# Hyena plus RG-LRU block: input-projection prefetch depth and the PSUM tags of the first pass over x

A Trainium2 kernel in Tile, reviewed for correctness before it was run.

## The reference

~~~python
import math
import jax, jax.numpy as jnp
from jax import lax
import numpy as np
D_MODEL = 1024
BATCH = 1
SEQ = 4096
DEPTH = 1
D_HYENA = 768
D_LRU = 768
D_MIX = D_HYENA + D_LRU
N_HYENA_GROUPS = 12
N_LRU_HEADS = 12
LRU_HEAD_DIM = D_LRU // N_LRU_HEADS
D_IN = 4 * D_HYENA + 2 * D_LRU
HYENA_SHORT_CONV = 3
LRU_CONV = 4
FILTER_EMB_DIM = 33
FILTER_BANDS = (FILTER_EMB_DIM - 1) // 2
FILTER_HIDDEN = 64
FILTER_TARGET = 1e-2
FAST_DECAY_PCT = 0.3
SLOW_DECAY_PCT = 1.5
MIN_DECAY = math.log(FILTER_TARGET) / FAST_DECAY_PCT
MAX_DECAY = math.log(FILTER_TARGET) / SLOW_DECAY_PCT
LRU_C = 8.0
EPS = 1e-6
kernel_name = "hymba_hyena_rglru_bidir_block"
def _rmsnorm(x, g):
    xf = x.astype(jnp.float32)
    y = xf * lax.rsqrt(jnp.mean(xf * xf, axis=-1, keepdims=True) + EPS)
    return (y * g.astype(jnp.float32)).astype(x.dtype)
def _dwconv(u, w, b, pad_lo, pad_hi):
    L = u.shape[1]
    up = jnp.pad(u, ((0, 0), (pad_lo, pad_hi), (0, 0)))
    y = b
    for k in range(w.shape[0]):
        y = y + up[:, k:k + L, :] * w[k]
    return y
def _hyena_filter(L, w1, b1, f1, w2, b2, f2, w3, b3, f3, w4):
    f32 = jnp.float32
    t = jnp.linspace(0.0, 1.0, L, dtype=f32)[:, None]
    w = (2.0 * math.pi / L) * jnp.arange(L, dtype=f32)[:, None]
    f = jnp.linspace(1e-4, FILTER_BANDS - 1, FILTER_BANDS, dtype=f32)[None, :]
    z = jnp.concatenate([t, jnp.cos(w * f), -jnp.sin(w * f)], axis=-1)
    h = jnp.sin(f1.astype(f32) * (z @ w1.astype(f32) + b1.astype(f32)))
    h = jnp.sin(f2.astype(f32) * (h @ w2.astype(f32) + b2.astype(f32)))
    h = jnp.sin(f3.astype(f32) * (h @ w3.astype(f32) + b3.astype(f32)))
    h = h @ w4.astype(f32)
    deltas = jnp.linspace(MIN_DECAY, MAX_DECAY, D_HYENA, dtype=f32)
    window = jnp.exp(-t * jnp.abs(deltas)[None, :])
    h_fwd = h[:, :D_HYENA] * window
    h_bwd = h[:, D_HYENA:] * window
    k = jnp.concatenate([h_fwd, jnp.zeros((1, D_HYENA), f32), h_bwd[:0:-1]], axis=0)
    return k / (jnp.sum(jnp.abs(k), axis=0, keepdims=True) + EPS)
def _fft_conv(u, k):
    L = u.shape[1]
    U = jnp.fft.rfft(u, n=2 * L, axis=1)
    K = jnp.fft.rfft(k, n=2 * L, axis=0)
    return jnp.fft.irfft(U * K[None], n=2 * L, axis=1)[:, :L]
def _lin_comb(c1, c2):
    a1, b1 = c1
    a2, b2 = c2
    return a1 * a2, a2 * b1 + b2
def _rglru_dir(xb, wa, ba, wx, bx, lam):
    B, L, _ = xb.shape
    xh = xb.reshape(B, L, N_LRU_HEADS, LRU_HEAD_DIM)
    r = jax.nn.sigmoid(jnp.einsum('blhi,hij->blhj', xh, wa).reshape(B, L, D_LRU) + ba)
    i = jax.nn.sigmoid(jnp.einsum('blhi,hij->blhj', xh, wx).reshape(B, L, D_LRU) + bx)
    log_a = -LRU_C * r * jax.nn.softplus(-lam)
    a = jnp.exp(log_a)
    mult = jnp.sqrt(-jnp.expm1(2.0 * log_a))
    mult = mult.at[:, 0].set(1.0)
    _, h = lax.associative_scan(_lin_comb, (a, mult * (i * xb)), axis=1)
    return h
def setup_inputs(seed: int = 0) -> dict:
    key = jax.random.key(seed)
    ks = iter(jax.random.split(key, 40))
    f32 = jnp.float32
    def nrm(shape, scale):
        return jax.random.normal(next(ks), shape, f32) * scale
    x = jax.random.normal(next(ks), (BATCH, SEQ, D_MODEL), f32)
    a_c = jax.random.uniform(next(ks), (DEPTH, 2, D_LRU), f32, 0.9, 0.999)
    a_base = a_c ** (1.0 / LRU_C)
    lru_lam = jnp.log(a_base) - jnp.log1p(-a_base)
    return {
        "x": x,
        "norm_g": 1.0 + nrm((DEPTH, D_MODEL), 0.02),
        "w_in": nrm((DEPTH, D_MODEL, D_IN), D_MODEL ** -0.5),
        "hy_conv_w": nrm((DEPTH, HYENA_SHORT_CONV, 3 * D_HYENA), HYENA_SHORT_CONV ** -0.5),
        "hy_conv_b": nrm((DEPTH, 3 * D_HYENA), 0.02),
        "flt_w1": nrm((DEPTH, FILTER_EMB_DIM, FILTER_HIDDEN), FILTER_EMB_DIM ** -0.5),
        "flt_b1": nrm((DEPTH, FILTER_HIDDEN), 0.02),
        "flt_f1": 1.0 + nrm((DEPTH, FILTER_HIDDEN), 0.02),
        "flt_w2": nrm((DEPTH, FILTER_HIDDEN, FILTER_HIDDEN), FILTER_HIDDEN ** -0.5),
        "flt_b2": nrm((DEPTH, FILTER_HIDDEN), 0.02),
        "flt_f2": 1.0 + nrm((DEPTH, FILTER_HIDDEN), 0.02),
        "flt_w3": nrm((DEPTH, FILTER_HIDDEN, FILTER_HIDDEN), FILTER_HIDDEN ** -0.5),
        "flt_b3": nrm((DEPTH, FILTER_HIDDEN), 0.02),
        "flt_f3": 1.0 + nrm((DEPTH, FILTER_HIDDEN), 0.02),
        "flt_w4": nrm((DEPTH, FILTER_HIDDEN, 2 * D_HYENA), FILTER_HIDDEN ** -0.5),
        "hy_skip": nrm((DEPTH, D_HYENA), 0.5),
        "lru_conv_w": nrm((DEPTH, LRU_CONV, D_LRU), LRU_CONV ** -0.5),
        "lru_conv_b": nrm((DEPTH, D_LRU), 0.02),
        "lru_wa": nrm((DEPTH, 2, N_LRU_HEADS, LRU_HEAD_DIM, LRU_HEAD_DIM), LRU_HEAD_DIM ** -0.5),
        "lru_ba": nrm((DEPTH, 2, D_LRU), 0.02),
        "lru_wx": nrm((DEPTH, 2, N_LRU_HEADS, LRU_HEAD_DIM, LRU_HEAD_DIM), LRU_HEAD_DIM ** -0.5),
        "lru_bx": nrm((DEPTH, 2, D_LRU), 0.02),
        "lru_lam": lru_lam,
        "hy_out_g": 1.0 + nrm((DEPTH, D_HYENA), 0.02),
        "lru_out_g": 1.0 + nrm((DEPTH, D_LRU), 0.02),
        "w_out": nrm((DEPTH, D_MIX, D_MODEL), D_MIX ** -0.5),
        "final_g": 1.0 + nrm((D_MODEL,), 0.02),
    }
def reference(x, norm_g, w_in, hy_conv_w, hy_conv_b, flt_w1, flt_b1, flt_f1,
              flt_w2, flt_b2, flt_f2, flt_w3, flt_b3, flt_f3, flt_w4, hy_skip,
              lru_conv_w, lru_conv_b, lru_wa, lru_ba, lru_wx, lru_bx, lru_lam,
              hy_out_g, lru_out_g, w_out, final_g):
    f32 = jnp.float32
    L = x.shape[1]
    for l in range(DEPTH):
        xn = _rmsnorm(x, norm_g[l])
        proj = jnp.einsum('bld,de->ble', xn, w_in[l]).astype(f32)
        o = 0
        hy_in = proj[..., o:o + 3 * D_HYENA]; o += 3 * D_HYENA
        hy_gate = proj[..., o:o + D_HYENA]; o += D_HYENA
        lru_in = proj[..., o:o + D_LRU]; o += D_LRU
        lru_gate = proj[..., o:o + D_LRU]
        hy = _dwconv(hy_in, hy_conv_w[l].astype(f32), hy_conv_b[l].astype(f32), 1, 1)
        v = hy[..., :D_HYENA]
        x0 = hy[..., D_HYENA:2 * D_HYENA]
        x1 = hy[..., 2 * D_HYENA:]
        kfilt = _hyena_filter(L, flt_w1[l], flt_b1[l], flt_f1[l], flt_w2[l], flt_b2[l],
                              flt_f2[l], flt_w3[l], flt_b3[l], flt_f3[l], flt_w4[l])
        u = v * x1
        y_hy = x0 * (_fft_conv(u, kfilt) + hy_skip[l].astype(f32) * u)
        xb = _dwconv(lru_in, lru_conv_w[l].astype(f32), lru_conv_b[l].astype(f32), 1, 2)
        h_f = _rglru_dir(xb, lru_wa[l, 0].astype(f32), lru_ba[l, 0].astype(f32),
                         lru_wx[l, 0].astype(f32), lru_bx[l, 0].astype(f32),
                         lru_lam[l, 0].astype(f32))
        h_b = _rglru_dir(xb[:, ::-1], lru_wa[l, 1].astype(f32), lru_ba[l, 1].astype(f32),
                         lru_wx[l, 1].astype(f32), lru_bx[l, 1].astype(f32),
                         lru_lam[l, 1].astype(f32))[:, ::-1]
        y_lru = h_f + h_b
        y_cat = jnp.concatenate([
            _rmsnorm(y_hy, hy_out_g[l]) * jax.nn.silu(hy_gate),
            _rmsnorm(y_lru, lru_out_g[l]) * jax.nn.silu(lru_gate)], axis=-1)
        y = jnp.einsum('ble,ed->bld', y_cat.astype(x.dtype), w_out[l])
        x = x + y.astype(x.dtype)
    return _rmsnorm(x, final_g)
_drawn_inputs = setup_inputs
def setup_inputs(seed=0):
    import zlib
    import numpy as np
    out = dict(_drawn_inputs(seed))
    spreads = {}
    factors = {'norm_g': 3.19,
     'hy_conv_b': 4.44,
     'flt_b1': 8.0,
     'flt_f1': 8.0,
     'flt_b2': 8.0,
     'flt_f2': 8.0,
     'flt_b3': 8.0,
     'flt_f3': 64.0,
     'lru_ba': 25.488,
     'lru_bx': 23.331,
     'hy_out_g': 35.928,
     'lru_out_g': 33.237,
     'final_g': 7.85}
    for name, (base, spread) in spreads.items():
        noise = np.random.default_rng([zlib.crc32(name.encode()), seed]).standard_normal(out[name].shape)
        drawn = base * np.exp(spread * noise) if base else spread * noise
        out[name] = __import__('jax').numpy.asarray(drawn.astype(out[name].dtype))
    for name, factor in factors.items():
        out[name] = (out[name] * factor).astype(out[name].dtype)
    return out
~~~

## The kernel before

This version deadlocked:

~~~text
DeadlockException: Deadlock detected!
Tile xt_1134 (needed by I-1139, InstDMACopy from kernel.py::188) is waiting for a slot of tag 'xt' (without tag= or offset=, a tile's tag is its name) of pool 'xp' (bufs=4); all of that tag's slots are held by xt_683, xt_684, xt_685, xt_686.
Tile raw_895 (needed by I-896, InstTensorCopy from kernel.py::246) is waiting for a slot of tag 'raw' (without tag= or offset=, a tile's tag is its name) of pool 'xpool' (bufs=2); all of that tag's slots are held by raw_804, raw_860.
Tile x_748 (needed by I-749, InstActivation from kernel.py::203) is waiting for a slot of tag 'x' (without tag= or offset=, a tile's tag is its name) of pool 'xpool' (bufs=12); all of that tag's slots are held by x_237, x_246, x_255, x_264, x_273, x_282, x_291, x_300, x_712, x_721, x_730, x_739.
Tile mm_770 (needed by I-771, InstMatmult from kernel.py::200) is waiting for a slot of tag 'mm' (without tag= or offset=, a tile's tag is its name) of pool 'psa' (bufs=3); all of that tag's slots are held by mm_743, mm_752, mm_761.
Tile w_4756 (needed by I-4757, InstTensorCopy from kernel.py::219) is waiting for a slot of tag 'w' (without tag= or offset=, a tile's tag is its name) of pool 'main' (bufs=10); all of that tag's slots are held by w_306, w_311, w_316, w_321, w_326, w_331, w_336, w_341, w_4746, w_4751.
[cut]
~~~

~~~python
import itertools
import math
from contextlib import ExitStack
import numpy as np
import concourse.bass as bass
import concourse.tile as tile
from concourse import mybir
from concourse.masks import make_identity
from concourse._compat import with_exitstack
F32 = mybir.dt.float32
F32R = mybir.dt.float32r
AF = mybir.ActivationFunctionType
ALU = mybir.AluOpType
PSUM = bass.MemoryType.PSUM
DRAM = bass.MemoryType.DRAM
P = 128
L = 4096
D = 1024
C = 768
CB = C // P
KT = D // P
TC = 512
NCH = L // TC
NX = 12
S3 = 0.85
AHEAD = 7
EPS = 1e-6
TWO_PI = 2.0 * math.pi
CW1 = 6.28125
CW2 = float(np.float32(np.floor((TWO_PI - CW1) * 2.0 ** 22) / 2.0 ** 22))
CW3 = float(np.float32(TWO_PI - CW1 - CW2))
MAGIC = 1.5 * 2.0 ** 23
PI_LO = 3.1415925
def shape_constants():
    f = np.float32
    t = np.linspace(0.0, 1.0, L, dtype=f)
    w = f(2.0 * math.pi / L) * np.arange(L, dtype=f)
    bands = np.linspace(1e-4, 15, 16, dtype=f)
    ang = (w[:, None] * bands[None, :]).astype(f).astype(np.float64)
    z = np.concatenate([t[:, None], np.cos(ang), -np.sin(ang)], 1).astype(f)
    zf = np.zeros((P, L), f)
    zf[:33] = z.T
    zf[64:97, 1:] = z[:0:-1].T
    tn = np.zeros((P, 64), f)
    tn[:64] = -t.reshape(64, 64)
    trev = np.ones(L, f)
    trev[1:] = t[:0:-1]
    tn[64:] = -trev.reshape(64, 64)
    lo, hi = math.log(1e-2) / 0.3, math.log(1e-2) / 1.5
    absd = np.abs(np.linspace(lo, hi, C, dtype=f))[None, :]
    pp = np.arange(128)[:, None].astype(np.float64)
    k1 = np.arange(64)[None, :].astype(np.float64)
    fa = np.zeros((128, 128))
    fa[:, :64] = np.cos(TWO_PI * pp * k1 / 128)
    fa[:, 64:] = -np.sin(TWO_PI * pp * k1 / 128)
    fa[:, 64] = np.cos(math.pi * pp[:, 0])
    j = np.arange(64)
    tb = np.zeros((128, 65, 128))
    ib = np.zeros((128, 65, 128))
    for k in range(65):
        th = TWO_PI * ((j[:, None] * (k + 128 * j[None, :])) % 8192) / 8192
        c, s = np.cos(th), np.sin(th)
        if k == 0 or k == 64:
            r = 0 if k == 0 else 64
            tb[r:r + 64, k, :64] = c
            tb[r:r + 64, k, 64:] = -s
        else:
            tb[:64, k, :64] = c
            tb[:64, k, 64:] = -s
            tb[64:, k, :64] = s
            tb[64:, k, 64:] = c
        wre = np.concatenate([c.T, s.T], 1)
        wim = np.concatenate([-s.T, c.T], 1)
        if k == 0:
            wre[:, 64:] = 0
            wim[:, 64:] = 0
        if k == 64:
            wre = np.concatenate([np.zeros((64, 64)), c.T], 1)
            wim = np.concatenate([np.zeros((64, 64)), -s.T], 1)
        ib[:64, k], ib[64:, k] = wre, wim
    p64 = np.arange(64)[None, :].astype(np.float64)
    kk = np.arange(64)[:, None].astype(np.float64)
    fi = np.zeros((128, 64))
    fi[:64] = 2 * np.cos(TWO_PI * kk * p64 / 128) / 8192
    fi[0] = 1.0 / 8192
    fi[64:] = -2 * np.sin(TWO_PI * kk * p64 / 128) / 8192
    fi[64] = np.cos(math.pi * p64[0]) / 8192
    return dict(c_zf=zf, c_tn=tn, c_absd=absd.astype(f), c_fa=fa.astype(f), c_tb=tb.astype(f),
                c_ib=ib.astype(f), c_fi=fi.astype(f))
@with_exitstack
def tile_hymba_block(ctx: ExitStack, tc: tile.TileContext, a: dict, out: bass.AP, dbg=None):
    nc = tc.nc
    dram = ctx.enter_context(tc.tile_pool(name="dram", bufs=1, space=DRAM))
    cst = ctx.enter_context(tc.tile_pool(name="cst", bufs=1))
    xs = [[dram.tile([P, 2, TC], F32, name=f"xs{n}_{kt}") for kt in range(KT)] for n in range(NCH)]
    xb_d = [dram.tile([P, L], F32, name=f"xbd{b}") for b in range(CB)]
    ut_d = dram.tile([L, C], F32, name="utd")
    x0_d = [dram.tile([P, L], F32, name=f"x0d{b}") for b in range(CB)]
    y_d = [[dram.tile([P, L], F32, name=f"yd{r}_{b}") for b in range(CB)] for r in range(2)]
    yf_d = [dram.tile([P, L], F32, name=f"yfd{b}") for b in range(CB)]
    s_d = [dram.tile([2, CB, P, TC], F32, name=f"sd{n}") for n in range(NCH)]
    ef_d = dram.tile([2, 64, 64, C], F32, name="efd")
    eu_d = dram.tile([2, 64, 64, C], F32, name="eud")
    ey_d = dram.tile([2, 64, 64, C], F32, name="eyd")
    ident = cst.tile([P, P], F32, name="ident")
    make_identity(nc, ident)
    ones = cst.tile([P, 1], F32, name="ones")
    nc.vector.memset(ones, 1.0)
    epsb = cst.tile([P, 1], F32, name="epsb")
    nc.vector.memset(epsb, EPS)
    rn = cst.tile([P, CB], F32, name="rn")
    main = ctx.enter_context(tc.tile_pool(name="main", bufs=1))
    psctx = ExitStack()
    pcfg = dict(pool=psctx.enter_context(tc.tile_pool(name="psa", bufs=1, space=PSUM)), mm=3, aux=2)
    right = ExitStack()
    xpool = right.enter_context(tc.tile_pool(name="xpool", bufs=1, side="right"))
    NW = 10
    def mm_ps():
        return pcfg["pool"].tile([P, TC], F32, name="mm", bufs=pcfg["mm"])
    def aux_ps():
        return pcfg["pool"].tile([P, 2, 512], F32, name="aux", bufs=pcfg["aux"])
    blocks = lambda ap: ap.rearrange("(b c) -> b c", c=P)
    rows2 = lambda ap: ap.rearrange("d (b c) -> (d b) c", c=P)
    groups = [
        [("ng", blocks(a["norm_g"][0]), 8), ("lcw", rows2(a["lru_conv_w"][0]), 24), ("lcb", blocks(a["lru_conv_b"][0]), 6),
         ("hcw", rows2(a["hy_conv_w"][0]), 54), ("hcb", blocks(a["hy_conv_b"][0]), 18)],
        [("ba", rows2(a["lru_ba"][0]), 12), ("bx", rows2(a["lru_bx"][0]), 12), ("lam", rows2(a["lru_lam"][0]), 12),
         ("hog", blocks(a["hy_out_g"][0]), 6), ("log", blocks(a["lru_out_g"][0]), 6)]
        + [(n, a["flt_" + n], 1) for n in ("b1", "f1", "b2", "f2", "b3", "f3")],
    ]
    par = {}
    def load_params(gi, eng):
        rows = cst.tile([P, P], F32, name="rows", bufs=2)
        nc.vector.memset(rows, 0.0)
        cols = cst.tile([P, P], F32, name=f"cols{gi}")
        r0 = 0
        for name, src, n in groups[gi]:
            w = src.shape[-1]
            for q in range(0, P, w):
                eng.dma_start(rows[r0:r0 + n, q:q + w], src)
            par[name] = (cols, r0)
            r0 += n
        ps = aux_ps()[:, 0, 0:P]
        nc.tensor.transpose(ps, rows, ident)
        nc.vector.tensor_copy(cols, ps)
    def prm(name, i):
        t, c0 = par[name]
        return t[:, c0 + i:c0 + i + 1]
    half_b = cst.tile([P, 24], F32, name="half_b")
    sp4 = cst.tile([P, 12], F32, name="sp4")
    nsp4 = cst.tile([P, 12], F32, name="nsp4")
    fb = cst.tile([P, 3], F32, name="fb")
    def derived_params():
        nc.vector.tensor_scalar(half_b, par["ba"][0][:, 0:24], 0.5, None, op0=ALU.mult)
        for li in range(3):
            nc.vector.tensor_tensor(fb[:, li:li + 1], prm(f"b{li + 1}", 0), prm(f"f{li + 1}", 0), ALU.mult)
        t = lambda n: cst.tile([P, 12], F32, name="sp_" + n)
        lam = par["lam"][0][:, par["lam"][1]:par["lam"][1] + 12]
        e = t("e")
        nc.scalar.activation(e, lam, AF.Abs)
        nc.scalar.activation(e, e, AF.Exp, scale=-1.0)
        s = t("s")
        nc.vector.tensor_scalar(s, e, 2.0, None, op0=ALU.add)
        nc.vector.reciprocal(s, s)
        nc.vector.tensor_tensor(s, e, s, ALU.mult)
        s2 = t("s2")
        nc.vector.tensor_tensor(s2, s, s, ALU.mult)
        acc = t("acc")
        nc.vector.memset(acc, 1.0 / 17)
        for k in range(15, 0, -2):
            nc.vector.tensor_tensor(acc, acc, s2, ALU.mult)
            nc.vector.tensor_scalar(acc, acc, 1.0 / k, None, op0=ALU.add)
        nc.vector.tensor_tensor(acc, acc, s, ALU.mult)
        nc.vector.tensor_scalar(e, lam, -1.0, 0.0, op0=ALU.mult, op1=ALU.max)
        nc.vector.scalar_tensor_tensor(acc, acc, 2.0, e, op0=ALU.mult, op1=ALU.add)
        nc.vector.tensor_scalar(sp4, acc, 4.0, None, op0=ALU.mult)
        nc.vector.tensor_scalar(nsp4, acc, -4.0, None, op0=ALU.mult)
    halo = cst.tile([P, 24, 3], F32, name="halo")
    nc.gpsimd.memset(halo, 0.0)
    def phase_x():
        tiles = []
        with tc.tile_pool(name="xp", bufs=1, side="right") as xp:
            for n in range(NCH):
                xt = [xp.tile([P, D], F32, name="xt", bufs=4) for _ in range(4)]
                ss = xp.tile([P, 4], F32, name="ss", bufs=2)
                for q in range(4):
                    t0 = n * TC + q * P
                    nc.sync.dma_start(xt[q], a["x"][0, t0:t0 + P, :])
                    sq = xp.tile([P, D], mybir.dt.bfloat16, name="sq", bufs=1)
                    nc.scalar.activation(sq, xt[q], AF.Square, accum_out=ss[:, q:q + 1])
                rt = xp.tile([P, 4], F32, name="rt", bufs=2)
                nc.scalar.activation(rt, ss, AF.Sqrt, bias=epsb, scale=1.0 / D)
                nc.vector.reciprocal(rt, rt)
                for q in range(4):
                    nc.vector.tensor_scalar(xt[q], xt[q], rt[:, q:q + 1], None, op0=ALU.mult)
                chunk = []
                for kt in range(KT):
                    ps = mm_ps()
                    for q in range(4):
                        nc.tensor.transpose(ps[:, q * P:(q + 1) * P], xt[q][:, kt * P:(kt + 1) * P], ident)
                    g = prm("ng", kt)
                    x = xpool.tile([P, 2, TC], F32R, name="x", bufs=NX)
                    nc.scalar.activation(x[:, 0], ps, AF.Copy, scale=g)
                    nc.vector.scalar_tensor_tensor(x[:, 1], ps, g, x[:, 0].bitcast(F32), op0=ALU.mult, op1=ALU.subtract)
                    nc.sync.dma_start(xs[n][kt], x.bitcast(F32))
                    chunk.append(x)
                yield n, chunk
    def load_x(n):
        chunk = []
        for kt in range(KT):
            x = xpool.tile([P, 2, TC], F32R, name="x", bufs=NX)
            nc.sync.dma_start(x.bitcast(F32), xs[n][kt])
            chunk.append(x)
        return chunk
    def load_w(e):
        stg = xpool.tile([P, KT, P], F32, name="s4", bufs=2)
        nc.sync.dma_start(stg, a["w_in"][0][:, e * P:(e + 1) * P].rearrange("(k p) e -> p k e", p=P))
        w = main.tile([P, 2, KT, P], F32R, name="w", bufs=NW)
        nc.vector.tensor_copy(w[:, 0], stg)
        nc.vector.tensor_tensor(w[:, 1], stg, w[:, 0].bitcast(F32), ALU.subtract)
        return w
    def inproj(es, chunks=None):
        get = lambda n: load_x(n) if chunks is None else next(chunks)[1]
        nxt = get(0)
        wt = {e: load_w(e) for e in es}
        for n in range(NCH):
            x = nxt
            for i, e in enumerate(es):
                if i == AHEAD and n + 1 < NCH:
                    nxt = get(n + 1)
                w = wt[e]
                ps = mm_ps()
                for kt in range(KT):
                    nc.tensor.matmul(ps, lhsT=w[:, 0, kt, :], rhs=x[kt][:, 0], start=kt == 0, stop=False)
                    nc.tensor.matmul(ps, lhsT=w[:, 0, kt, :], rhs=x[kt][:, 1], start=False, stop=False)
                    nc.tensor.matmul(ps, lhsT=w[:, 1, kt, :], rhs=x[kt][:, 0], start=False, stop=kt == KT - 1)
                consume(n, e, ps)
                yield
        if chunks is not None:
            for _ in chunks:
                pass
    def conv(n, hi, ps, w, b):
        K = len(w)
        last = n == NCH - 1
        R = xpool.tile([P, TC + 8], F32, name="raw", bufs=2)
        nc.gpsimd.tensor_copy(R[:, 0:K - 1], halo[:, hi, 0:K - 1])
        nc.scalar.activation(R[:, K - 1:K - 1 + TC], ps, AF.Copy)
        if last:
            nc.gpsimd.memset(R[:, K - 1 + TC:TC + 2 * K - 3], 0.0)
        else:
            nc.gpsimd.tensor_copy(halo[:, hi, 0:K - 1], R[:, TC:TC + K - 1])
        skip = K - 2 if n == 0 else 0
        N = TC + (K - 2 if last else 0)
        y = xpool.tile([P, TC + 8], F32, name="cv", bufs=3)
        nc.scalar.activation(y[:, :N], R[:, 0:N], AF.Identity, scale=w[0], bias=b)
        for k in range(1, K):
            nc.vector.scalar_tensor_tensor(y[:, :N], R[:, k:k + N], w[k], y[:, :N], op0=ALU.mult, op1=ALU.add)
        return y, skip, N, n * TC - (K - 2)
    def store_conv(res, dst):
        y, skip, N, t0 = res
        nc.sync.dma_start(dst[:, t0 + skip:t0 + N], y[:, skip:N])
    hold = {}
    def store_u(b, res):
        y, skip, N, t0 = res
        dst = ut_d[:, b * P:(b + 1) * P]
        ps = pcfg["pool"].tile([P, 4, P], F32, name="tp", bufs=1)
        for q in range(4):
            nc.tensor.transpose(ps[:, q, :], y[:, q * P:(q + 1) * P], ident)
        th = xpool.tile([P, 4, P], F32, name="ut", bufs=2)
        nc.scalar.activation(th, ps, AF.Copy)
        if skip:
            nc.sync.dma_start(dst[0:P - 1], th[1:, 0, :])
            nc.sync.dma_start(dst[P - 1:4 * P - 1].rearrange("(q t) c -> t q c", t=P), th[:, 1:, :])
        else:
            nc.sync.dma_start(dst[t0:t0 + TC].rearrange("(q t) c -> t q c", t=P), th)
        if N > TC:
            ps = pcfg["pool"].tile([P, 4, P], F32, name="tp", bufs=1)
            nc.tensor.transpose(ps[0:1, 0, :], y[:, TC:TC + 1], ident)
            th = xpool.tile([P, 4, P], F32, name="ut", bufs=2)
            nc.scalar.activation(th[0:1, 0], ps[0:1, 0], AF.Copy)
            nc.sync.dma_start(dst[L - 1:L], th[0:1, 0])
    def consume(n, e, ps):
        if 24 <= e < 30:
            i = e - 24
            store_conv(conv(n, 18 + i, ps, [prm("lcw", 6 * k + i) for k in range(4)], prm("lcb", i)), xb_d[i])
        elif e < 18:
            r = conv(n, e, ps, [prm("hcw", 18 * k + e) for k in range(3)], prm("hcb", e))
            if e < 6:
                hold[e] = r
            elif e < 12:
                store_conv(r, x0_d[e - 6])
            else:
                y, N = r[0], r[2]
                nc.vector.tensor_tensor(y[:, :N], y[:, :N], hold.pop(e - 12)[0][:, :N], ALU.mult)
                store_u(e - 12, r)
        else:
            g = xpool.tile([P, TC + 8], F32, name="cv", bufs=3)
            nc.scalar.activation(g[:, :TC], ps, AF.Silu)
            r, i = (0, e - 18) if e < 24 else (1, e - 30)
            nc.sync.dma_start(s_d[n][r, i], g[:, :TC])
    def phase_lru():
        T = 1024
        NT = L // T
        with tc.tile_pool(name="lru", bufs=1) as lp:
            for b in range(CB):
                wg = lp.tile([P, 4, P], F32, name="wg")
                nc.gpsimd.memset(wg, 0.0)
                for d in range(2):
                    for gi, nm in enumerate(("lru_wa", "lru_wx")):
                        for hh in range(2):
                            nc.sync.dma_start(wg[64 * hh:64 * hh + 64, 2 * d + gi, 64 * hh:64 * hh + 64],
                                              a[nm][0, d, 2 * b + hh])
                for d in range(2):
                    c = d * CB + b
                    col = lambda t: t[:, c:c + 1]
                    order = list(range(NT)) if d == 0 else list(range(NT - 1, -1, -1))
                    prev = None
                    for pair in (order[0:2], order[2:4]):
                        part = []
                        for n in pair:
                            sl = slice(n * T, (n + 1) * T)
                            xb = lp.tile([P, T], F32, name="xb", bufs=2)
                            nc.sync.dma_start(xb, xb_d[b][:, sl])
                            aa = lp.tile([P, T], F32, name="aa", bufs=3)
                            bb = lp.tile([P, T], F32, name="bb", bufs=3)
                            th = lp.tile([P, T], F32, name="th", bufs=2)
                            m2 = lp.tile([P, T], F32, name="m2", bufs=2)
                            for gi, t in enumerate((th, bb)):
                                ps = aux_ps()
                                for h in range(2):
                                    nc.tensor.matmul(ps[:, h], lhsT=wg[:, 2 * d + gi, :], rhs=xb[:, h * 512:(h + 1) * 512],
                                                     start=True, stop=True)
                                nc.scalar.activation(t, ps.rearrange("p h t -> p (h t)"), AF.Tanh, scale=0.5,
                                                     bias=half_b[:, 12 * gi + c:12 * gi + c + 1])
                            nc.scalar.activation(aa, th, AF.Exp, scale=col(nsp4), bias=col(nsp4))
                            nc.scalar.activation(th, th, AF.Tanh, scale=col(sp4), bias=col(sp4))
                            nc.vector.tensor_tensor(m2, aa, aa, ALU.mult)
                            nc.vector.scalar_tensor_tensor(m2, m2, 1.0, th, op0=ALU.add, op1=ALU.mult)
                            nc.vector.scalar_tensor_tensor(bb, bb, 1.0, xb, op0=ALU.add, op1=ALU.mult)
                            part.append((n, sl, aa, bb, m2))
                            yield
                        for _, _, _, _, m2 in part:
                            nc.scalar.activation(m2, m2, AF.Sqrt, scale=0.25)
                        for n, sl, aa, bb, m2 in part:
                            if n == order[0]:
                                f = 0 if d == 0 else T - 1
                                nc.vector.memset(m2[:, f:f + 1], 0.5)
                            nc.vector.tensor_tensor(bb, bb, m2, ALU.mult)
                            if d == 0:
                                ini = 0.0 if prev is None else prev[:, T - 1:T]
                                nc.vector.tensor_tensor_scan(bb, aa, bb, ini, op0=ALU.mult, op1=ALU.add)
                                nc.sync.dma_start(yf_d[b][:, sl], bb)
                            else:
                                hf = lp.tile([P, T], F32, name="hf", bufs=1)
                                nc.sync.dma_start(hf, yf_d[b][:, sl])
                                ini = 0.0 if prev is None else prev[:, 0:1]
                                nc.vector.tensor_tensor_scan(bb[:, ::-1], aa[:, ::-1], bb[:, ::-1], ini,
                                                             op0=ALU.mult, op1=ALU.add)
                                nc.vector.tensor_tensor(hf, hf, bb, ALU.add)
                                nc.sync.dma_start(y_d[1][b][:, sl], hf)
                            prev = bb
                        yield
    NH = 384
    def hv(t):
        return t[:, :, 0:NH]
    def cv2(t):
        return t.rearrange("p (h c) -> p h c", h=2)
    def phase_filter():
        with ExitStack() as st:
            hid = []
            for i in range(2):
                t = main.tile([P, 2, KT, P], F32R, name="w", bufs=NW).bitcast(F32).rearrange("p a b c -> p (a b c)")
                nc.sync.dma_start(t, a["c_zf"][:, i * 2048:(i + 1) * 2048])
                hid.append(t)
            yield
            with tc.tile_pool(name="flm", bufs=1) as fm:
                T = 1024
                for li, (nm, kk_) in enumerate((("w1", 33), ("w2", 64), ("w3", 64))):
                    wb = fm.tile([P, P], F32, name="b" + nm)
                    nc.vector.memset(wb, 0.0)
                    nc.sync.dma_start(wb[0:kk_, 0:64], a["flt_" + nm][0])
                    nc.sync.dma_start(wb[64:64 + kk_, 64:], a["flt_" + nm][0])
                    for n in range(L // T):
                        hc = hid[n // 2][:, n % 2 * T:(n % 2 + 1) * T]
                        ps = aux_ps()
                        for q in range(2):
                            nc.tensor.matmul(ps[:, q], lhsT=wb, rhs=hc[:, q * 512:(q + 1) * 512], start=True, stop=True)
                        ar = fm.tile([P, T], F32, name="ar", bufs=2)
                        nc.scalar.activation(ar, ps.rearrange("p h t -> p (h t)"), AF.Identity, scale=prm(f"f{li + 1}", 0),
                                             bias=fb[:, li:li + 1])
                        kk = fm.tile([P, T], F32, name="kk", bufs=2)
                        nc.vector.tensor_scalar(kk, ar, 1.0 / TWO_PI, MAGIC, op0=ALU.mult, op1=ALU.add)
                        nc.vector.tensor_scalar(kk, kk, MAGIC, None, op0=ALU.subtract)
                        for cw in (CW1, CW2, CW3):
                            nc.vector.scalar_tensor_tensor(ar, kk, -cw, ar, op0=ALU.mult, op1=ALU.add)
                        nc.vector.tensor_scalar(ar, ar, PI_LO, -PI_LO, op0=ALU.min, op1=ALU.max)
                        nc.scalar.activation(hc, ar, AF.Sin)
                        yield
                nc.vector.memset(hid[0][64:, 0:1], 0.0)
            fw = st.enter_context(tc.tile_pool(name="flt", bufs=1))
            w4 = fw.tile([P, C], F32, name="w4")
            nc.sync.dma_start(w4[0:64, :], a["flt_w4"][0, :, 0:C])
            nc.sync.dma_start(w4[64:, :], a["flt_w4"][0, :, C:2 * C])
            absd = fw.tile([P, C], F32, name="absd")
            nc.sync.dma_start(absd, a["c_absd"].partition_broadcast(P)[:, 0, :])
            tn = fw.tile([P, 64], F32, name="tn")
            nc.sync.dma_start(tn, a["c_tn"])
            fa = fw.tile([P, P], F32, name="fa")
            nc.sync.dma_start(fa, a["c_fa"])
            lhs = []
            for i in range(3):
                t = fw.tile([P, 2, 64], F32, name=f"lh{i}")
                nc.gpsimd.memset(t, 0.0)
                lhs.append(t)
            hv3 = [t.rearrange("k (p j) -> k p j", j=64) for t in hid]
            ev = ef_d.rearrange("r k j c -> (r k) j c")
            JB = 1
            kw = fw.tile([P, JB + 1, C], F32, name="kw", bufs=2)
            nc.vector.memset(kw[:, JB, :], 0.0)
            for grp in list(range(1, 64 // JB)) + [0]:
                for jj in range(JB):
                    j = grp * JB + jj
                    lh = lhs[j % 3]
                    for i in range(2):
                        for q in range(2):
                            nc.gpsimd.tensor_copy(lh[64 * i:64 * i + 64, i, 32 * q:32 * q + 32],
                                                  hv3[q][64 * i:64 * i + 64, :, j])
                    win = fw.tile([P, C], F32, name="win", bufs=2)
                    nc.scalar.activation(win, absd, AF.Exp, scale=tn[:, j:j + 1])
                    ps = aux_ps()
                    for h in range(2):
                        nc.tensor.matmul(ps[:, h, :NH], lhsT=lh.rearrange("k h p -> k (h p)"), rhs=w4[:, h * NH:(h + 1) * NH],
                                         start=True, stop=True)
                    nc.vector.tensor_tensor(cv2(kw[:, jj]), hv(ps), cv2(win), ALU.mult)
                kn = fw.tile([P, JB + 1, C], F32, name="kw", bufs=2)
                acc = kn[:, JB, :]
                nc.vector.tensor_reduce(acc, kw.rearrange("p j c -> p c j"), axis=mybir.AxisListType.X, op=ALU.add,
                                        apply_absolute_value=True)
                if grp == 0:
                    pn = aux_ps()[:, 0, 0:CB]
                    for b in range(CB):
                        nc.tensor.matmul(pn[:, b:b + 1], lhsT=acc[:, b * P:(b + 1) * P], rhs=ones, start=True, stop=True)
                    nc.vector.tensor_scalar(rn, pn, EPS, None, op0=ALU.add)
                    nc.vector.reciprocal(rn, rn)
                    skr = fw.tile([P, C], F32, name="win", bufs=2)[0:1]
                    nc.sync.dma_start(skr, a["hy_skip"])
                    pr = aux_ps()
                    for h in range(2):
                        nc.tensor.matmul(pr[0:1, h, :NH], lhsT=ones, rhs=acc[:, h * NH:(h + 1) * NH], start=True, stop=True)
                    nc.vector.scalar_tensor_tensor(cv2(skr), hv(pr)[0:1], EPS, cv2(skr), op0=ALU.add, op1=ALU.mult)
                    nc.vector.tensor_tensor(kw[0:1, 0, :], kw[0:1, 0, :], skr, ALU.add)
                stg = fw.tile([P, JB, C], F32, name="stg", bufs=2)
                for jj in range(JB):
                    ps = aux_ps()
                    for h in range(2):
                        nc.tensor.matmul(ps[:, h, :NH], lhsT=fa, rhs=kw[:, jj, h * NH:(h + 1) * NH], start=True, stop=True)
                    nc.scalar.activation(cv2(stg[:, jj]), hv(ps), AF.Copy)
                nc.sync.dma_start(ev[:, grp * JB:(grp + 1) * JB, :], stg)
                kw = kn
                yield 0.8
    def phase_u():
        JB = 2
        with tc.tile_pool(name="uu", bufs=1) as up:
            f0 = up.tile([P, P], F32, name="f0")
            nc.sync.dma_start(f0[0:64], a["c_fa"][0:64])
            nc.sync.dma_start(f0[64:], a["c_fa"][0:64])
            fu = up.tile([P, 2, P], F32R, name="fu")
            nc.vector.tensor_copy(fu[:, 0], f0)
            nc.vector.tensor_tensor(fu[:, 1], f0, fu[:, 0].bitcast(F32), ALU.subtract)
            ev = eu_d.rearrange("r k j c -> (r k) j c")
            uv = ut_d.rearrange("(p j) c -> p j c", j=64)
            for g in range(64 // JB):
                ui = up.tile([64, JB, C], F32, name="uin", bufs=3)
                nc.sync.dma_start(ui, uv[:, g * JB:(g + 1) * JB, :])
                t = up.tile([P, JB, C], F32R, name="ut", bufs=2)
                nc.vector.tensor_copy(t[0:64], ui)
                nc.vector.tensor_tensor(t[64:], ui, t[0:64].bitcast(F32), ALU.subtract)
                stg = up.tile([P, JB, C], F32, name="ustg", bufs=3)
                for j in range(JB):
                    ps = aux_ps()
                    for h in range(2):
                        for w in range(2):
                            nc.tensor.matmul(ps[:, h, :NH], lhsT=fu[:, w], rhs=t[:, j, h * NH:(h + 1) * NH],
                                             start=w == 0, stop=w == 1)
                    nc.scalar.activation(cv2(stg[:, j]), hv(ps), AF.Copy)
                nc.sync.dma_start(ev[:, g * JB:(g + 1) * JB, :], stg)
                yield 3.0
    sgn = cst.tile([P, 1], F32, name="sgn")
    nc.vector.memset(sgn[0:64], -1.0)
    nc.vector.memset(sgn[64:], 1.0)
    def phase_mid():
        with tc.tile_pool(name="mid", bufs=1) as mp:
            def load(src, s, name):
                t = mp.tile([P, C], F32, name=name, bufs=3)
                nc.sync.dma_start(t, src[:, s].rearrange("r j c -> r j c"))
                return t
            def tabs(k):
                r = []
                for nm in ("c_tb", "c_ib"):
                    t = mp.tile([P, P], F32, name=nm, bufs=3)
                    nc.sync.dma_start(t, a[nm][:, k, :])
                    r.append(t)
                return r
            def dft(w, t):
                ps = aux_ps()
                for h in range(2):
                    nc.tensor.matmul(ps[:, h, :NH], lhsT=w, rhs=t[:, h * NH:(h + 1) * NH], start=True, stop=True)
                return hv(ps)
            def spectrum(ef, eu, tb):
                ph = dft(tb, ef)
                ha = mp.tile([P, C], F32, name="ha", bufs=2)
                hb = mp.tile([P, C], F32, name="hb", bufs=2)
                nc.scalar.activation(cv2(ha)[0:64], ph[0:64], AF.Copy)
                nc.vector.tensor_copy(cv2(ha)[64:], ph[0:64])
                nc.scalar.activation(cv2(hb)[64:], ph[64:], AF.Copy)
                nc.scalar.activation(cv2(hb)[0:64], ph[64:], AF.Copy)
                pu = dft(tb, eu)
                us = mp.tile([P, C], F32, name="us", bufs=2)
                nc.scalar.activation(cv2(us)[0:64], pu[64:], AF.Copy)
                nc.vector.tensor_copy(cv2(us)[64:], pu[0:64])
                r = mp.tile([P, C], F32, name="r", bufs=2)
                nc.vector.tensor_tensor(cv2(r), pu, cv2(ha), ALU.mult)
                nc.gpsimd.tensor_tensor(us, us, hb, ALU.mult)
                nc.vector.scalar_tensor_tensor(r, us, sgn, r, op0=ALU.mult, op1=ALU.add)
                return r
            def inverse(terms, s):
                ps = aux_ps()
                for h in range(2):
                    for m, (w, t) in enumerate(terms):
                        nc.tensor.matmul(ps[:, h, :NH], lhsT=w, rhs=t[:, h * NH:(h + 1) * NH], start=m == 0,
                                         stop=m == len(terms) - 1)
                o = mp.tile([P, C], F32, name="o", bufs=2)
                nc.scalar.activation(cv2(o), hv(ps), AF.Copy)
                nc.sync.dma_start(ey_d[:, s].rearrange("r j c -> r j c"), o)
            pend = None
            for k in range(64):
                ef, eu = load(ef_d, k, "ef"), load(eu_d, k, "eu")
                terms = []
                for kk in ((0, 64) if k == 0 else (k,)):
                    tb, ib = tabs(kk)
                    terms.append((ib, spectrum(ef, eu, tb)))
                    yield 1.5
                if pend is not None:
                    inverse(*pend)
                yield 1.5
                pend = (terms, k)
            inverse(*pend)
    def phase_iy():
        JB = 16
        with tc.tile_pool(name="iy", bufs=1) as ip:
            fi = ip.tile([P, 64], F32, name="fi")
            nc.sync.dma_start(fi, a["c_fi"])
            ev = ey_d.rearrange("r k j c -> (r k) j c")
            for b in range(CB):
                y = ip.tile([P, L], F32, name="yh", bufs=2)
                nc.sync.dma_start(y, x0_d[b])
                for g in range(64 // JB):
                    ps = aux_ps().rearrange("p h (j q) -> p (h j) q", q=64)
                    for j in range(JB):
                        if j % 8 == 0:
                            e = ip.tile([P, 8, P], F32, name="e", bufs=5)
                            j0 = g * JB + j
                            nc.sync.dma_start(e, ev[:, j0:j0 + 8, b * P:(b + 1) * P])
                        nc.tensor.matmul(ps[:, j, :], lhsT=e[:, j % 8, :], rhs=fi, start=True, stop=True)
                    v = y.rearrange("c (p j) -> c p j", j=64)[:, :, g * JB:(g + 1) * JB]
                    nc.vector.scalar_tensor_tensor(v, ps.rearrange("c j p -> c p j"), rn[:, b:b + 1], v,
                                                   op0=ALU.mult, op1=ALU.mult)
                    yield 5.5
                nc.sync.dma_start(y_d[0][b], y)
    def phase_out():
        T = 256
        with tc.tile_pool(name="oa", bufs=1) as oa, tc.tile_pool(name="ob", bufs=1, side="right") as ob:
            gfin = ob.tile([P, D], F32, name="gfin")
            nc.sync.dma_start(gfin, a["final_g"].partition_broadcast(P))
            wos = []
            for i in range(2 * CB):
                stg = ob.tile([P, D], F32, name="ostg", bufs=2)
                nc.sync.dma_start(stg, a["w_out"][0, i * P:(i + 1) * P, :])
                g = prm("hog", i) if i < CB else prm("log", i - CB)
                w = (main.tile([P, 2, KT, P], F32R, name="w", bufs=NW) if i < NW
                     else ob.tile([P, 2, KT, P], F32R, name=f"w{i}")).rearrange("p h k e -> p h (k e)")
                nc.scalar.activation(w[:, 0], stg, AF.Copy, scale=g)
                nc.vector.scalar_tensor_tensor(w[:, 1], stg, g, w[:, 0].bitcast(F32), op0=ALU.mult, op1=ALU.subtract)
                wos.append(w)
            for m in range(L // T):
                os_ = []
                for q in range(2):
                    o = ob.tile([P, D], F32, name="o", bufs=4)
                    nc.sync.dma_start(o, a["x"][0, m * T + q * P:m * T + (q + 1) * P, :])
                    os_.append(o)
                for r in range(2):
                    S = oa.tile([P, CB, T], F32, name="S", bufs=2)
                    y = oa.tile([P, CB, T], F32, name="y", bufs=2)
                    t0 = m * T % TC
                    nc.sync.dma_start(S, s_d[m * T // TC][r].rearrange("i p t -> p i t")[:, :, t0:t0 + T])
                    for b in range(CB):
                        nc.sync.dma_start(y[:, b, :], y_d[r][b][:, m * T:(m + 1) * T])
                    nc.vector.tensor_tensor(S, S, y, ALU.mult)
                    nc.scalar.activation(y, y, AF.Square)
                    A = oa.tile([P, 2, CB, T], F32R, name="A", bufs=2)
                    nc.scalar.activation(A[:, 0], S, AF.Copy)
                    nc.vector.tensor_tensor(A[:, 1], S, A[:, 0].bitcast(F32), ALU.subtract)
                    sy = oa.tile([P, T], F32, name="sy", bufs=2)
                    nc.vector.tensor_reduce(sy, y.rearrange("p b t -> p t b"), axis=mybir.AxisListType.X, op=ALU.add)
                    pss = mm_ps()[:, 0:2]
                    for q in range(2):
                        nc.tensor.matmul(pss[:, q:q + 1], lhsT=sy[:, q * P:(q + 1) * P], rhs=ones, start=True, stop=True)
                    rr = ob.tile([P, 2], F32, name="rr", bufs=4)
                    nc.scalar.activation(rr, pss, AF.Sqrt, scale=1.0 / C, bias=epsb)
                    nc.vector.reciprocal(rr, rr)
                    for q in range(2):
                        ps = aux_ps()
                        for h in range(2):
                            sl = slice(h * 512, (h + 1) * 512)
                            for b in range(CB):
                                w = wos[r * CB + b]
                                ht, lt = A[:, 0, b, q * P:(q + 1) * P], A[:, 1, b, q * P:(q + 1) * P]
                                nc.tensor.matmul(ps[:, h], lhsT=ht, rhs=w[:, 0, sl], start=b == 0, stop=False)
                                nc.tensor.matmul(ps[:, h], lhsT=ht, rhs=w[:, 1, sl], start=False, stop=False)
                                nc.tensor.matmul(ps[:, h], lhsT=lt, rhs=w[:, 0, sl], start=False, stop=b == CB - 1)
                        o = os_[q]
                        nc.vector.scalar_tensor_tensor(o, ps.rearrange("p h c -> p (h c)"), rr[:, q:q + 1], o,
                                                       op0=ALU.mult, op1=ALU.add)
                for q in range(2):
                    o = os_[q]
                    sq = ob.tile([P, D], F32, name="osq", bufs=2)
                    fs = ob.tile([P, 1], F32, name="fs", bufs=4)
                    nc.scalar.activation(sq, o, AF.Square, accum_out=fs)
                    nc.scalar.activation(fs, fs, AF.Sqrt, scale=1.0 / D, bias=epsb)
                    nc.vector.reciprocal(fs, fs)
                    nc.vector.scalar_tensor_tensor(sq, o, fs, gfin, op0=ALU.mult, op1=ALU.mult)
                    nc.sync.dma_start(out[0, m * T + q * P:m * T + (q + 1) * P, :], sq)
    uvp = lambda i: [i, 12 + i]
    def weave(*streams):
        st = [[g, n, 0.0] for g, n in streams]
        while st:
            x = min(st, key=lambda v: v[2] / v[1])
            try:
                w = next(x[0])
                x[2] += 1.0 if w is None else w
            except StopIteration:
                st.remove(x)
    flt = phase_filter()
    p1 = inproj([24, 25, 26, 27, 28, 29] + uvp(0), phase_x())
    load_params(0, nc.gpsimd)
    for _ in range(4):
        next(p1)
    load_params(1, nc.sync)
    derived_params()
    next(flt)
    weave((itertools.islice(p1, 20), 20), (itertools.islice(flt, 12), 12))
    weave((p1, 40), (flt, 32 * 1.6))
    weave((inproj(uvp(1) + uvp(2) + uvp(3) + uvp(4) + uvp(5)), 80), (phase_lru(), 72))
    psctx.close()
    pcfg.update(pool=psctx.enter_context(tc.tile_pool(name="psb", bufs=1, space=PSUM)), mm=2, aux=3)
    weave((itertools.chain(inproj(list(range(6, 12)) + [18, 19, 20]), inproj([21, 22, 23] + list(range(30, 36)))), 144),
          (itertools.chain(phase_u(), phase_mid(), phase_iy()), (32 * 3.0 + 64 * 3.0 + 24 * 5.5) * S3))
    right.close()
    phase_out()
    psctx.close()
    if dbg:
        for name, dst in dbg.items():
            src = dict(x0=x0_d, xb=xb_d, yh=y_d[0], yl=y_d[1])[name]
            for b in range(CB):
                nc.sync.dma_start(dst[b * P:(b + 1) * P], src[b])
_INS = ['x', 'norm_g', 'w_in', 'hy_conv_w', 'hy_conv_b', 'flt_w1', 'flt_b1', 'flt_f1', 'flt_w2', 'flt_b2', 'flt_f2',
        'flt_w3', 'flt_b3', 'flt_f3', 'flt_w4', 'hy_skip', 'lru_conv_w', 'lru_conv_b', 'lru_wa', 'lru_ba', 'lru_wx',
        'lru_bx', 'lru_lam', 'hy_out_g', 'lru_out_g', 'w_out', 'final_g']
def kernel(**inputs):
    import concourse.bacc as _bacc
    from concourse.bass_utils import run_bass_kernel_spmd as _run
    nc = _bacc.Bacc("TRN2", target_bir_lowering=False, num_devices=1)
    arrays, args = {}, {}
    given = {name: np.ascontiguousarray(inputs[name]) for name in _INS}
    given.update(shape_constants())
    for name, v in given.items():
        arrays[f"in_{name}_dram"] = v
        args[name] = nc.dram_tensor(f"in_{name}_dram", v.shape, mybir.dt.from_np(v.dtype), kind="ExternalInput").ap()
    out = nc.dram_tensor("out_0_dram", (1, L, D), F32, kind="ExternalOutput").ap()
    with tile.TileContext(nc, schedule_with_timeline_sim=True) as tc:
        tile_hymba_block(tc, args, out)
    r = _run(nc, [arrays], core_ids=[0])
    return r.results[0]["out_0_dram"]
~~~

## The change

The first projection pass normalises x, transposes it through the PE, splits it into a high and a low float32r part, and prefetches the next chunk while the current one is still multiplied. The change gives those transposes a PSUM tag of their own, `xt`, so that they no longer take turns with the projection accumulators in `mm`. One `mm` slot pays for the new bank, and the next chunk is requested before the fourth output block instead of the eighth.

~~~diff
--- before.py
+++ after.py
@@ -22,9 +22,9 @@
 TC = 512
 NCH = L // TC
 NX = 12
 S3 = 0.85
-AHEAD = 7
+AHEAD = 3
 EPS = 1e-6
 TWO_PI = 2.0 * math.pi
 CW1 = 6.28125
 CW2 = float(np.float32(np.floor((TWO_PI - CW1) * 2.0 ** 22) / 2.0 ** 22))
@@ -110,9 +110,9 @@
     nc.vector.memset(epsb, EPS)
     rn = cst.tile([P, CB], F32, name="rn")
     main = ctx.enter_context(tc.tile_pool(name="main", bufs=1))
     psctx = ExitStack()
-    pcfg = dict(pool=psctx.enter_context(tc.tile_pool(name="psa", bufs=1, space=PSUM)), mm=3, aux=2)
+    pcfg = dict(pool=psctx.enter_context(tc.tile_pool(name="psa", bufs=1, space=PSUM)), mm=2, aux=2)
     right = ExitStack()
     xpool = right.enter_context(tc.tile_pool(name="xpool", bufs=1, side="right"))
     NW = 10
     def mm_ps():
@@ -194,9 +194,9 @@
                 for q in range(4):
                     nc.vector.tensor_scalar(xt[q], xt[q], rt[:, q:q + 1], None, op0=ALU.mult)
                 chunk = []
                 for kt in range(KT):
-                    ps = mm_ps()
+                    ps = pcfg["pool"].tile([P, TC], F32, name="xt", bufs=1)
                     for q in range(4):
                         nc.tensor.transpose(ps[:, q * P:(q + 1) * P], xt[q][:, kt * P:(kt + 1) * P], ident)
                     g = prm("ng", kt)
                     x = xpool.tile([P, 2, TC], F32R, name="x", bufs=NX)
~~~

## The check

The check is the build for the chip, then a run in the instruction-level simulator with its race detector on. The run must end, and the outputs must be finite and agree with the reference within bounds. The ways it can end:

A. it passes
B. a data race: two accesses to the same memory (SBUF, PSUM or DRAM) that nothing orders, a PSUM bank conflict among them
C. a semaphore race: a wait that different increments can meet, or an increment or clear that is not ordered with a wait and can change what the wait sees
D. deadlock or hang: instructions wait on each other for ever, whether the build finds the cycle, the simulator stops, or the run times out
E. NaN or inf turns up in an output or on the way
F. wrong values: finite, but they differ from the reference by more than the check allows
G. a read of memory that was never written or still holds another tile's data, or an access out of bounds
H. the build refuses the kernel: no space, an operand or instruction that the hardware rules do not allow, or a check of the builder such as low-precision accumulation
I. the chip stops the program with an error

## The review, before the run

**The cycle before the change.** `NX = 12` holds one chunk of 8 x tiles plus 4 of the next.
- At `i == 7` the code requested the next chunk. Its fifth x tile had to wait for chunk n's tiles, whose last readers are the block-7 matmuls.
- Three transposes ahead of those matmuls held all three `mm` slots. Tiles of one tag are first written in code order, so block 7's accumulator queued behind them and the wait closed.

**The same point now (least trusted).** At `i == 3` of chunk n, kt 0–3 of chunk n+1 take the four free x slots.
- The kt=4 transposes fill the single `xt` bank, and their ACT copy waits for an x slot. kt 5–7 wait for the `xt` bank.
- Blocks 3–7 of chunk n need only `mm`, `raw`, `cv`, `tp` and `ut`. No tile of chunk n+1's transposes comes ahead of them in those tags.
- Block 7 therefore runs, x(n,0) is released, and kt=4 proceeds.
- The SBUF `xt` tag (bufs=4) for chunk n+2 waits only for chunk n+1's transposes, which by then can finish. It is in pool `xp`, so the shared name is harmless.

**PSUM space.** The PSUM page gives 8 banks of 2 KiB per partition. In `psa`, mm 2 + aux 2×2 + tp 1 + `xt` 1 = 8. In `psb`, mm 2 + aux 3×2 = 8. Neither `tp` nor `xt` is touched there, because blocks 12–17 and `phase_x` are finished.

**SBUF space.** The diff does not alter it. The SBUF page leaves about 208 KiB per partition, 212,992 bytes.
- The LRU phase is tightest: xpool 71,840 + main 81,920 + cst about 3,450 + lru 55,296 ≈ 212,500.
- First phase with filter: about 208,700. `iy`: about 210,700.

**Other slots.**
- `cv` 3: `hold` keeps one, its partner takes one, one is spare.
- `w` 10: eight projection tiles plus two filter `hid` tiles. The earlier report shows two second-pass w tiles already holding the other slots, so the filter had released `hid`.
- Later `inproj` calls have 10, 9 and 9 blocks, all above `AHEAD`. Their x loads can wait without holding anything that the current chunk needs.
- LRU `bb` 3: the previous tile plus a pair.
- `phase_mid`: `r` has 2 slots, and k=0 makes two r tiles. r for k=1 waits for `inverse` of k=0, which needs one `aux`. ph of k=1 frees one after the `ha`/`hb` copies, so it advances.

**Ordering through DRAM.** Program order defines these dependencies, and the yield counts are unchanged.
- `x0_d` is complete after 72 of 144 projection yields, at weave fraction 0.50.
- `phase_iy` starts at (96+193.5)/357 ≈ 0.81, so it never reads unwritten x0.
- `xb_d` is finished in the first pass, and `ut_d` before `phase_u`.
- `xs` loads follow their stores.

**Reads and bounds.** `raw` has 520 columns and the largest read ends at 517. The tail is zeroed in the last chunk, and `halo` starts at zero. The transposes fill all four quarters of the `xt` bank before ACT reads it. The DVE subtraction needs ACT's `x[:, 0]`, which orders the two PSUM readers.

**Values.** The arithmetic is the same. The three-term float32r product, the convolution offsets, the LRU identity (1+a²)·tanh(−log a), and the resets at each direction's start agree with the reference. The remaining numeric doubt is the filter with `flt_f3` scaled by 64; its matmuls are fp32 and the sine argument is reduced in three steps.

Remaining risk: the earlier build stopped at scheduling, so it gives no evidence about later builder checks or the simulated values.

Chances: A 84%, B 2%, C 1%, D 6%, E 1%, F 3%, G 1%, H 2%, I 0%.
Forecast: A

## The result

The version passed the check.

## Why

**The cycle that was removed.** The earlier report decides the main question. The first pass has eight output blocks, and `AHEAD = 7` fetched the next chunk just ahead of block 7.

The held x tiles are eight in steps of nine (`x_237` to `x_300`) and then four more (`x_712` to `x_739`). The first eight are chunk 0 and the four are kt 0–3 of chunk 1, so `x_748` is kt=4. Each kt creates one PSUM tile, four transposes and then its x tile. Hence `mm_743`, `mm_752`, `mm_761` and `mm_770` belong to kt 4 to 7.

In code order, chunk 0's x tiles come first, then kt=4's ACT copy, then the transposes of kt 5–7, then block 7's matmuls. The kt=4 copy waits for an x slot that block 7, later in the code, must release. Block 7's accumulator stands behind `mm_770` in tag `mm`, and `mm_770` waits for slots that kt 4–6 hold.

**What breaks it.** The line `ps = pcfg["pool"].tile([P, TC], F32, name="xt", bufs=1)` takes the transposes out of that queue.
- kt=4 may still wait for an x slot, with kt 5–7 behind it in the single `xt` bank.
- Blocks 3–7 of the current chunk ask only for `mm`, `raw`, `cv`, `tp` and `ut`, and none of these waits for one of `phase_x`'s transposes.
- Block 7 finishes, chunk n's x tiles come free, and kt=4 goes on.

By reading, `AHEAD = 3` alone would not have helped: kt 4–6 would still fill `mm`, now ahead of blocks 3–7 (not run). By the same reading, giving the new tile the name `mm` and that tag's `bufs` would restore the cycle (not run).

**PSUM space.** `mm=2, aux=2` plus `tp` and `xt` give 2 + 4 + 1 + 1 = 8 banks of 2 KiB. Leaving `mm=3` would need nine, and the PSUM page gives eight, so the pool would not fit (not run).

**Right chunk per trip.** `if i == AHEAD and n + 1 < NCH` must fire once in every chunk but the last. The block lists have 8, 10, 9 and 9 entries, so index 3 exists in each. A value of 8 would never fire in the first pass; `nxt` would stay chunk 0 and every later chunk would multiply the wrong x (not run).

**Ordering in the new bank.** Four transposes fill all 512 columns before ACT reads them. DVE reads the same bank afterwards, because its instruction also needs `x[:, 0].bitcast(F32)`, which ACT writes. The next transposes wait for both readers through the slot's release.

**The rest of the kernel.** The number of `yield` calls is unchanged, so the weaves alternate their streams as before; within a projection stream each fetch is traced four blocks earlier. The edit changes no arithmetic. The pass covers the filter, the scans and the DFT stages, which the deadlocked build had not reached as results.

**Not settled.** No run separates the three edits, so whether the `xt` tag with `AHEAD = 7` would also build is not run. Neither timing nor the size of the numerical margin is shown.

## On a chip

The pass does not show how close the chip's Exp, Tanh, Sqrt and Sin come to the reference here: the ScalarE page describes them as piecewise cubics with per-function error budgets, and `flt_f3` is scaled by 64 before a Sin. Whether the simulator models those tables bit for bit, and how the float32r three-term products round on the chip, rests on nothing shown. No chip run is shown.

## The review in hindsight

The forecast was right. The deciding step was to rebuild the cycle from the earlier report and then ask the same question at the new fetch point: "No tile of chunk n+1's transposes comes ahead of them in those tags." That checks the property that matters, namely what blocks 3–7 need, and does not rely on the change merely looking like a remedy. The bank count, "mm 2 + aux 2×2 + tp 1 + `xt` 1 = 8", closed the other likely failure.

There is one small gap. The review treats the new tag and the smaller `AHEAD` together and does not say that the tag carries the repair while the smaller `AHEAD` by itself would leave `mm` blocked. The code shows this: eight transposed tiles against four free x slots stall at kt=4 wherever in the chunk the fetch stands.

The tightest figure, about 212,500 bytes of about 208 KiB per partition in the LRU phase, was an estimate with little room, and the review does not show how padding enters it. "The diff does not alter it" was by itself no proof that it fitted; the pass shows that it does.

## What to carry to other kernels

When a prefetch shares a slot tag with the work that must finish to free the prefetch's own destination, write down both tags in code order and look for a ring. Moving the fetch earlier does not open such a ring by itself; a separate tag takes out that one link, and it must then be checked that the remaining work needs nothing else that the stalled prefetch holds or is queued for ahead of it. Recount the PSUM banks whenever a tag is added, and check that the index which triggers the fetch occurs in every block list that uses it.
